# A change to a kernel

A Trainium2 kernel in Tile. Each change is traced through the code before it is run; then its result is given, and at the end why.

## The inputs

From the reference program:

~~~python
D_MODEL = 1024
BATCH = 1
SEQ = 1024
DEPTH = 1
D_INNER = 2 * D_MODEL
D_ATTN = D_INNER // 2
D_SSM = D_INNER - D_ATTN
SB_HEAD_DIM = 64
SB_HEADS = D_ATTN // SB_HEAD_DIM
SSM_HEAD_DIM = 64
SSM_HEADS = D_SSM // SSM_HEAD_DIM
SSM_GROUPS = 2
SSM_STATE = 128
CONV_WIDTH = 4
SSD_CHUNK = 128
Q_BLOCK = 128
NORM_EPS = 1e-6
D_XBC = D_SSM + 2 * SSM_GROUPS * SSM_STATE
D_PROJ = 4 * D_ATTN + D_XBC + SSM_HEADS + D_SSM
DT_MIN = 1e-3
DT_MAX = 1e-1
kernel_name = "hybrid_stickbreak_ssd_layer"
_drawn_inputs = setup_inputs
def setup_inputs(seed: int = 0) -> dict:
    key = jax.random.key(seed)
    ks = jax.random.split(key, 16)
    f = jnp.float32
    nrm = jax.random.normal
    x = nrm(ks[0], (BATCH, SEQ, D_MODEL), f)
    c = nrm(ks[1], (BATCH, D_MODEL), f)
    w_ada = nrm(ks[2], (DEPTH, D_MODEL, 3 * D_MODEL), f) * D_MODEL ** -0.5
    b_ada = 0.02 * nrm(ks[3], (DEPTH, 3 * D_MODEL), f)
    norm_in_gain = 1.0 + 0.1 * nrm(ks[4], (DEPTH, D_MODEL), f)
    w_in = nrm(ks[5], (DEPTH, D_MODEL, D_PROJ), f) * D_MODEL ** -0.5
    conv_w = nrm(ks[6], (DEPTH, CONV_WIDTH, D_XBC), f) * CONV_WIDTH ** -0.5
    conv_b = 0.02 * nrm(ks[7], (DEPTH, D_XBC), f)
    dt0 = jnp.exp(jax.random.uniform(ks[8], (DEPTH, SSM_HEADS), f, math.log(DT_MIN), math.log(DT_MAX)))
    dt_bias = dt0 + jnp.log(-jnp.expm1(-dt0))
    a_log = jnp.log(jax.random.uniform(ks[9], (DEPTH, SSM_HEADS), f, 1.0, 16.0))
    d_skip = 1.0 + 0.1 * nrm(ks[10], (DEPTH, SSM_HEADS), f)
    sb_norm_gain = 1.0 + 0.1 * nrm(ks[11], (DEPTH, D_ATTN), f)
    ssm_norm_gain = 1.0 + 0.1 * nrm(ks[12], (DEPTH, D_SSM), f)
    w_out = nrm(ks[13], (DEPTH, D_INNER, D_MODEL), f) * D_INNER ** -0.5
    norm_f_gain = 1.0 + 0.1 * nrm(ks[14], (D_MODEL,), f)
    return {"x": x, "c": c, "w_ada": w_ada, "b_ada": b_ada, "norm_in_gain": norm_in_gain,
            "w_in": w_in, "conv_w": conv_w, "conv_b": conv_b, "dt_bias": dt_bias,
            "a_log": a_log, "d_skip": d_skip, "sb_norm_gain": sb_norm_gain,
            "ssm_norm_gain": ssm_norm_gain, "w_out": w_out, "norm_f_gain": norm_f_gain}
def setup_inputs(seed=0):
    import zlib
    import numpy as np
    out = dict(_drawn_inputs(seed))
    spreads = {}
    factors = {'conv_b': 7.982, 'd_skip': 4.35}
    for name, (base, spread) in spreads.items():
        noise = np.random.default_rng([zlib.crc32(name.encode()), seed]).standard_normal(out[name].shape)
        drawn = base * np.exp(spread * noise) if base else spread * noise
        out[name] = jnp.asarray(drawn.astype(out[name].dtype))
    for name, factor in factors.items():
        out[name] = (out[name] * factor).astype(out[name].dtype)
    return out
~~~

## The kernel

This version passes the check below.

~~~python
from contextlib import ExitStack
import concourse.bass as bass
import concourse.tile as tile
from concourse import mybir
from concourse.masks import make_identity
from concourse._compat import with_exitstack
F32 = mybir.dt.float32
F32R = mybir.dt.float32r
AF = mybir.ActivationFunctionType
ALU = mybir.AluOpType
AX = mybir.AxisListType
P = 128
S = 1024
D = 1024
KT = 8
TB = 8
HALF = 512
DP = 6672
EPS = 1e-6
C_Q, C_K, C_V, C_Z, C_XBC, C_DT, C_ZS = 0, 1024, 2048, 3072, 4096, 5632, 5648
@with_exitstack
def hybrid_layer_kernel(
    ctx: ExitStack,
    tc: tile.TileContext,
    x: bass.AP,
    c: bass.AP,
    w_ada: bass.AP,
    b_ada: bass.AP,
    norm_in_gain: bass.AP,
    w_in: bass.AP,
    conv_w: bass.AP,
    conv_b: bass.AP,
    dt_bias: bass.AP,
    a_log: bass.AP,
    d_skip: bass.AP,
    sb_norm_gain: bass.AP,
    ssm_norm_gain: bass.AP,
    w_out: bass.AP,
    norm_f_gain: bass.AP,
    out: bass.AP,
):
    nc = tc.nc
    V, A, G, T, SP = nc.vector, nc.scalar, nc.gpsimd, nc.tensor, nc.sync
    cp = ctx.enter_context(tc.tile_pool(name="cp", bufs=1))
    hp = ctx.enter_context(tc.tile_pool(name="hp", bufs=1))
    wp = ctx.enter_context(tc.tile_pool(name="wp", bufs=2))
    sp = ctx.enter_context(tc.tile_pool(name="sp", bufs=2))
    dr = ctx.enter_context(tc.tile_pool(name="dr", bufs=1, space=bass.MemoryType.DRAM))
    pj = ctx.enter_context(tc.tile_pool(name="pj", bufs=3, space=bass.MemoryType.PSUM))
    pz = ctx.enter_context(tc.tile_pool(name="pz", bufs=2, space=bass.MemoryType.PSUM))
    pt = ctx.enter_context(tc.tile_pool(name="pt", bufs=2, space=bass.MemoryType.PSUM))
    pv = ctx.enter_context(tc.tile_pool(name="pv", bufs=1, space=bass.MemoryType.PSUM))
    uid = [0]
    def mk(pool, tag, shape, dtype=F32, bufs=None):
        uid[0] += 1
        kw = {} if bufs is None else {"bufs": bufs}
        return pool.tile(shape, dtype, tag=tag, name=f"{tag}_{uid[0]}", **kw)
    def const(name, shape, dtype=F32):
        return cp.tile(shape, dtype, tag=name, name=name)
    def big(dtype=F32):
        return mk(sp, "big", [P, S], dtype, bufs=8)
    def bank(pool, tag):
        return mk(pool, tag, [P, HALF])
    rows = mk(sp, "cbm", [P, 2, P], bufs=2)[:, 0, :]
    G.memset(rows, 0.0)
    A.dma_start(rows[0:8, :], c.rearrange("o (k p) -> (o k) p", p=P))
    A.dma_start(rows[8:24, :], b_ada[:, 0:2048].rearrange("o (k p) -> (o k) p", p=P))
    A.dma_start(rows[24:32, :], norm_in_gain.rearrange("o (k p) -> (o k) p", p=P))
    A.dma_start(rows[32:80, :], conv_w.rearrange("o t (k p) -> (o t k) p", p=P))
    A.dma_start(rows[80:92, :], conv_b.rearrange("o (k p) -> (o k) p", p=P))
    A.dma_start(rows[92:100, :], sb_norm_gain.rearrange("o (k p) -> (o k) p", p=P))
    A.dma_start(rows[100:108, :], ssm_norm_gain.rearrange("o (k p) -> (o k) p", p=P))
    dsk = const("dsk", [8, 2])
    A.dma_start(dsk, d_skip.rearrange("o (k e) -> (o k) e", e=2))
    dsk_rows = const("dsk_rows", [8, P])
    V.tensor_copy(dsk_rows.rearrange("k (e r) -> k e r", e=2),
                  dsk.unsqueeze(2).broadcast_to([8, 2, 64]))
    dtb = const("dtb", [P, 16])
    A.dma_start(dtb, dt_bias.broadcast_to([P, 16]))
    alog = const("alog", [P, 16])
    A.dma_start(alog, a_log.broadcast_to([P, 16]))
    ident = const("ident", [P, P])
    make_identity(nc, ident)
    ones = const("ones", [P, P])
    G.memset(ones, 1.0)
    tri = const("tri", [P, P])
    G.affine_select(out=tri, in_=ones, compare_op=ALU.is_ge, fill=0.0, base=0,
                    pattern=[[1, P]], channel_multiplier=-1)
    trigt = mk(sp, "cbm", [P, 2, P], bufs=2)[:, 0, :]
    G.affine_select(out=trigt, in_=ones, compare_op=ALU.is_gt, fill=0.0, base=0,
                    pattern=[[-1, P]], channel_multiplier=1)
    eps_t = const("eps_t", [P, 2])
    G.memset(eps_t[:, 0:1], EPS)
    G.memset(eps_t[:, 1:2], 4.0 * EPS)
    pr = bank(pv, "pv")
    T.transpose(pr[:, :P], rows, ident)
    cols = const("cols", [P, P])
    V.tensor_copy(cols, pr[:, :P])
    pr = bank(pv, "pv")
    T.transpose(pr[:, :8], dsk_rows, ident[0:8, 0:8])
    dcol = const("dcol", [P, 8])
    V.tensor_copy(dcol, pr[:, :8])
    cw = const("cw", [P, 60])
    V.tensor_scalar_mul(cw, cols[:, 32:92], 0.5)
    cact = const("cact", [P, 8])
    A.activation(cact, cols[:, 0:8], AF.Tanh, scale=0.5)
    V.scalar_tensor_tensor(cact, cact, 1.0, cols[:, 0:8], op0=ALU.add, op1=ALU.mult)
    V.tensor_scalar_mul(cact, cact, 0.5)
    aneg = const("aneg", [P, 16])
    A.activation(aneg, alog, AF.Exp)
    V.tensor_scalar_mul(aneg, aneg, -1.0)
    def run(gen):
        for _ in gen:
            pass
    def chain(*gens):
        for g_ in gens:
            yield from g_
    def weave(*parts, until_first=False):
        live = [[g_, tot, 0.0] for g_, tot in parts]
        head = live[0]
        while live if not until_first else head in live:
            it = min(live, key=lambda z: z[2] / z[1])
            try:
                it[2] += next(it[0])
            except StopIteration:
                live.remove(it)
    h_hi, h_lo = [None] * KT, [None] * KT
    def split_w(raw, hi_ap, lo_ap):
        A.copy(hi_ap, raw)
        G.tensor_tensor(lo_ap, raw, hi_ap.bitcast(F32), op=ALU.subtract)
    def wtile(dtype, tag):
        return mk(wp, tag, [P, S], dtype)
    def load_f(col):
        raw = wtile(F32, "raw")
        SP.dma_start(raw[:, :KT * P].rearrange("p (k f) -> p k f", f=P),
                     w_in[0][:, col:col + P].rearrange("(k p) f -> p k f", p=P))
        return raw
    def split_f(raw):
        n = KT * P
        whi, wlo = wtile(F32R, "whi"), wtile(F32R, "wlo")
        split_w(raw[:, :n], whi[:, :n], wlo[:, :n])
        return whi, wlo
    def mm_f(ps, whi, wlo, k):
        ws = slice(k * P, (k + 1) * P)
        for n, (w, h) in enumerate(((whi, h_hi[k]), (whi, h_lo[k]), (wlo, h_hi[k]))):
            for b in range(2):
                T.matmul(ps[b], w[:, ws], h[:, b * HALF:(b + 1) * HALF],
                         start=(k == 0 and n == 0), stop=(k == KT - 1 and n == 2))
    def inproj_f(col, res):
        whi, wlo = split_f(load_f(col))
        ps = [bank(pj, "pj"), bank(pj, "pj")]
        for k in range(KT):
            mm_f(ps, whi, wlo, k)
            yield 1.3
        res.append(ps)
    def inproj_v(vc, with_dt, v_tiles, dt_raw):
        n = 272 if with_dt else 256
        wts = {}
        for k0, k1 in (((0, 3), (3, 6), (6, 8)) if with_dt else ((0, 4), (4, 8))):
            nk = k1 - k0
            if k0 < 6:
                raw, whi, wlo = wtile(F32, "raw"), wtile(F32R, "whi"), wtile(F32R, "wlo")
            else:
                raw = mk(sp, "th", [P, S], bufs=1)
                whi, wlo = mk(sp, "yo", [P, S], F32R, bufs=2), mk(sp, "yo", [P, S], F32R, bufs=2)
            rv = raw[:, :nk * n].rearrange("p (k f) -> p k f", f=n)
            rs = slice(k0 * P, k1 * P)
            SP.dma_start(rv[:, :, :256], w_in[0][rs, C_V + vc * 256:C_V + (vc + 1) * 256]
                         .rearrange("(k p) f -> p k f", p=P))
            if with_dt:
                SP.dma_start(rv[:, :, 256:272], w_in[0][rs, C_DT:C_DT + 16]
                             .rearrange("(k p) f -> p k f", p=P))
            split_w(raw[:, :nk * n], whi[:, :nk * n], wlo[:, :nk * n])
            for k in range(k0, k1):
                wts[k] = (whi, wlo, slice((k - k0) * n, (k - k0 + 1) * n))
        for i in range(TB):
            ps = bank(pj, "pj")
            ts_ = slice(i * P, (i + 1) * P)
            for k in range(KT):
                whi, wlo, ws = wts[k]
                T.matmul(ps[:, :n], h_hi[k][:, ts_], whi[:, ws], start=(k == 0), stop=False)
                T.matmul(ps[:, :n], h_hi[k][:, ts_], wlo[:, ws], start=False, stop=False)
                T.matmul(ps[:, :n], h_lo[k][:, ts_], whi[:, ws], start=False, stop=(k == KT - 1))
            for j in range(2):
                A.copy(v_tiles[j][:, i * P:(i + 1) * P], ps[:, j * P:(j + 1) * P])
            if with_dt:
                V.tensor_tensor(dt_raw[:, i, :], ps[:, 256:272], dtb, op=ALU.add)
            yield 2.6
    def v_alloc():
        return [mk(sp, "v", [P, S], bufs=3) for _ in range(2)]
    xt = []
    ssq = const("ssq", [P, TB])
    rstd = const("rstd", [P, TB])
    for i in range(TB):
        t = big()
        SP.dma_start(t, x[0, i * P:(i + 1) * P, :])
        xt.append(t)
    def aw_tile(k, s):
        n = 2 * k + s
        if n < 8:
            tag = f"h{'hl'[s]}{7 - k}"
            return hp.tile([P, KT, P], F32, tag=tag, name=f"aw{n}")
        tag, bufs = (("bc", 4), ("v", 3), ("bc", 4), ("v", 3), ("bc", 4), ("v", 3), ("bc", 4), ("be", 3))[n - 8]
        return mk(sp, tag, [P, KT, P], bufs=bufs)
    aws = []
    first = []
    for k in range(KT):
        pair = []
        for s in range(2):
            aw = aw_tile(k, s)
            SP.dma_start(aw, w_ada[0][:, s * D + k * P:s * D + (k + 1) * P]
                         .rearrange("(k p) f -> p k f", p=P))
            pair.append(aw)
        aws.append(pair)
        if k < 2:
            first.append(load_f(C_XBC + (10 if k == 0 else 8) * P))
    for i in range(TB):
        junk = mk(sp, "om", [P, 1028], bufs=2)
        A.activation(junk[:, :S], xt[i], AF.Square, accum_out=ssq[:, i:i + 1])
        A.activation(rstd[:, i:i + 1], ssq[:, i:i + 1], AF.Sqrt, scale=1.0 / D, bias=eps_t[:, 0:1])
        V.reciprocal(rstd[:, i:i + 1], rstd[:, i:i + 1])
        V.tensor_scalar_mul(xt[i], xt[i], rstd[:, i:i + 1])
    shc = const("shc", [P, 8])
    gsc = const("gsc", [P, 8])
    for n in range(2):
        whi, wlo = mk(sp, "sq", [P, S], F32R, bufs=2), mk(sp, "be", [P, S], F32R, bufs=3)
        split_w(first[n], whi, wlo)
        first[n] = (whi, wlo)
    ps_c = [bank(pj, "pj"), bank(pj, "pj")]
    ps_b = [bank(pj, "pj"), bank(pz, "pz")]
    for k in range(KT):
        pa = bank(pv, "pv")
        for kk in range(KT):
            T.matmul(pa[:, 1:2], aws[k][1][:, kk, :], cact[:, kk:kk + 1],
                     start=(kk == 0), stop=(kk == KT - 1))
        acc = mk(sp, "cd", [P, P], bufs=2)
        V.tensor_scalar_mul(acc, aws[k][0][:, 0, :], cact[:, 0:1])
        for kk in range(1, KT):
            V.scalar_tensor_tensor(acc, aws[k][0][:, kk, :], cact[:, kk:kk + 1], acc,
                                   op0=ALU.mult, op1=ALU.add)
        T.matmul(pa[:, 0:1], acc, ones[:, 0:1], start=True, stop=True)
        V.tensor_tensor(shc[:, k:k + 1], pa[:, 0:1], cols[:, 8 + k:9 + k], op=ALU.add)
        V.tensor_tensor(gsc[:, k:k + 1], pa[:, 1:2], cols[:, 16 + k:17 + k], op=ALU.add)
        V.tensor_scalar(gsc[:, k:k + 1], gsc[:, k:k + 1], 1.0, cols[:, 24 + k:25 + k],
                        op0=ALU.add, op1=ALU.mult)
        hh = hp.tile([P, S], F32R, tag=f"hh{k}", name=f"hh{k}")
        hl = hp.tile([P, S], F32R, tag=f"hl{k}", name=f"hl{k}")
        hf = mk(sp, "at", [P, S], bufs=2)
        for hb in range(2):
            ptt = bank(pt, "pt")
            for q in range(4):
                i = hb * 4 + q
                T.transpose(ptt[:, q * P:(q + 1) * P], xt[i][:, k * P:(k + 1) * P], ident)
            sl = slice(hb * HALF, (hb + 1) * HALF)
            A.activation(hf[:, sl], ptt, AF.Identity, scale=gsc[:, k:k + 1], bias=shc[:, k:k + 1])
        V.tensor_copy(hh, hf)
        V.tensor_tensor(hl, hf, hh.bitcast(F32), op=ALU.subtract)
        h_hi[k], h_lo[k] = hh, hl
        mm_f(ps_c, *first[0], k)
        mm_f(ps_b, *first[1], k)
    def conv_post(j, ps, dst):
        u = mk(sp, "om", [P, 1028], bufs=2)
        G.memset(u[:, 0:3], 0.0)
        for b in range(2):
            A.copy(u[:, 3 + b * HALF:3 + (b + 1) * HALF], ps[b])
        V.tensor_scalar(dst, u[:, 3:3 + S], cw[:, 36 + j:37 + j], cw[:, 48 + j:49 + j],
                        op0=ALU.mult, op1=ALU.add)
        for tap in range(2, -1, -1):
            V.scalar_tensor_tensor(dst, u[:, tap:tap + S], cw[:, 12 * tap + j:12 * tap + j + 1],
                                   dst, op0=ALU.mult, op1=ALU.add)
        th = mk(sp, "th", [P, S], bufs=1)
        A.activation(th, dst, AF.Tanh)
        V.scalar_tensor_tensor(dst, th, 1.0, dst, op0=ALU.add, op1=ALU.mult)
    def conv_tile(j, dst):
        res = []
        yield from inproj_f(C_XBC + j * P, res)
        conv_post(j, res[0], dst)
    u_d = dr.tile([KT, P, S], F32, tag="u_d", name="u_d")
    y_d = dr.tile([KT, P, S], F32, tag="y_d", name="y_d")
    sq_s = mk(sp, "sq", [P, S], bufs=2)
    xs = [None] * 8
    Cg, Bg = [None, None], [None, None]
    Cg[0] = mk(sp, "bc", [P, S], bufs=4)
    Bg[0] = mk(sp, "bc", [P, S], bufs=4)
    conv_post(10, ps_c, Cg[0])
    conv_post(8, ps_b, Bg[0])
    v_cur = v_alloc()
    tmp3 = mk(sp, "st", [P, 4, P], bufs=2)
    dt_raw = tmp3[:, 3, :].rearrange("p (i h) -> p i h", h=16)
    run(inproj_v(0, True, v_cur, dt_raw))
    def xs_tiles(js):
        for j in js:
            xs[j] = big()
            yield from conv_tile(j, xs[j])
    def bc_tiles(g):
        Cg[g] = mk(sp, "bc", [P, S], bufs=4)
        yield from conv_tile(10 + g, Cg[g])
        Bg[g] = mk(sp, "bc", [P, S], bufs=4)
        yield from conv_tile(8 + g, Bg[g])
    dt_f = dt_raw.rearrange("p i h -> p (i h)")
    ex = tmp3[:, 0, :]
    V.scalar_tensor_tensor(ex, dt_f, -1.0, dt_f, op0=ALU.mult, op1=ALU.min)
    A.activation(ex, ex, AF.Exp)
    den = tmp3[:, 1, :]
    V.tensor_scalar_add(den, ex, 2.0)
    V.reciprocal(den, den)
    V.tensor_tensor(ex, ex, den, op=ALU.mult)
    usq = den
    V.tensor_tensor(usq, ex, ex, op=ALU.mult)
    ser = tmp3[:, 2, :]
    NT = 10
    V.tensor_scalar(ser, usq, 1.0 / (2 * NT + 1), 1.0 / (2 * NT - 1), op0=ALU.mult, op1=ALU.add)
    for n in range(NT - 2, -1, -1):
        V.tensor_tensor(ser, ser, usq, op=ALU.mult)
        V.tensor_scalar_add(ser, ser, 1.0 / (2 * n + 1))
    V.tensor_tensor(ser, ser, ex, op=ALU.mult)
    dt_t = const("dt_t", [P, TB, 16])
    dt_tf = dt_t.rearrange("p i h -> p (i h)")
    V.tensor_scalar(dt_tf, dt_f, 0.0, None, op0=ALU.max)
    V.scalar_tensor_tensor(dt_tf, ser, 2.0, dt_tf, op0=ALU.mult, op1=ALU.add)
    ld = tmp3[:, 1, :].rearrange("p (i h) -> p i h", h=16)
    ldf = ld.rearrange("p i h -> p (i h)")
    V.tensor_tensor(ld, dt_t, aneg.unsqueeze(1).broadcast_to([P, TB, 16]), op=ALU.mult)
    pr = bank(pt, "pt")
    T.matmul(pr[:, 0:P], tri, ldf, start=True, stop=True)
    T.matmul(pr[:, P:2 * P], trigt, ldf, start=True, stop=True)
    T.matmul(pr[:, 2 * P:3 * P], ldf, tri, start=True, stop=True)
    acum = const("acum", [P, TB, 16])
    V.tensor_copy(acum.rearrange("p i h -> p (i h)"), pr[:, 0:P])
    dte = const("dte", [P, TB, 16])
    A.activation(dte.rearrange("p i h -> p (i h)"), pr[:, P:2 * P], AF.Exp)
    acT = mk(sp, "cbm", [P, 2, P], bufs=2)[:, 0, :]
    V.tensor_copy(acT, pr[:, 2 * P:3 * P])
    acT_d = dr.tile([P, P], F32, tag="acT_d", name="acT_d")
    A.dma_start(acT_d, acT)
    run(xs_tiles(range(0, 4)))
    def ssd_group(g):
        Ct, Bt = Cg[g], Bg[g]
        st = None
        hs = slice(8 * g, 8 * g + 8)
        for ch in range(TB):
            ts_ = slice(ch * P, (ch + 1) * P)
            abc = mk(sp, "be", [P, 8, P], bufs=3)
            r0 = ch * 16 + 8 * g
            A.dma_start(abc, acT_d[r0:r0 + 8, :].unsqueeze(0).broadcast_to([P, 8, P]))
            m = mk(sp, "at", [P, 8, P], bufs=2)
            for h in range(8):
                V.tensor_scalar(m[:, h, :], abc[:, h, :], acum[:, ch, 8 * g + h:8 * g + h + 1], 0.0,
                                op0=ALU.subtract, op1=ALU.min)
            A.activation(m, m, AF.Exp)
            A.activation(abc, abc, AF.Exp)
            cd = mk(sp, "cd", [P, P], bufs=2)[:, 0:8]
            V.tensor_copy(cd, abc[:, :, P - 1])
            pc = bank(pt, "pt")
            T.matmul(pc[:, 0:P], Bt[:, ts_], Ct[:, ts_], start=True, stop=True)
            T.transpose(pc[:, P:2 * P], Bt[:, ts_], ident)
            cbm = mk(sp, "cbm", [P, 2, P], bufs=2)
            V.tensor_tensor(cbm[:, 0, :], pc[:, 0:P], tri, op=ALU.mult)
            V.tensor_copy(cbm[:, 1, :], pc[:, P:2 * P])
            V.tensor_tensor(m, m, cbm[:, 0:1, :].broadcast_to([P, 8, P]), op=ALU.mult)
            px = bank(pt, "pt")
            for j in range(4):
                T.transpose(px[:, j * P:(j + 1) * P], xs[4 * g + j][:, ts_], ident)
            xd = mk(sp, "yo", [P, 2, 8, 64], bufs=2)
            V.tensor_tensor(xd[:, 0], px.rearrange("p (h r) -> p h r", r=64),
                            dt_t[:, ch, hs].unsqueeze(2).broadcast_to([P, 8, 64]), op=ALU.mult)
            py = bank(pz, "pz")
            if ch > 0:
                G.tensor_tensor(abc, abc, Ct[:, ts_].unsqueeze(1).broadcast_to([P, 8, P]), op=ALU.mult)
            for j in range(4):
                for e in range(2):
                    h = 2 * j + e
                    po = py[64 * e:64 * e + 64, j * P:(j + 1) * P]
                    T.matmul(po, xd[:, 0, h, :], m[:, h, :], start=True, stop=(ch == 0))
                if ch > 0:
                    for e in range(2):
                        h = 2 * j + e
                        po = py[64 * e:64 * e + 64, j * P:(j + 1) * P]
                        T.matmul(po, st[:, h, :], abc[:, h, :], start=False, stop=True)
            for j in range(4):
                jj = 4 * g + j
                V.scalar_tensor_tensor(xs[jj][:, ts_], xs[jj][:, ts_], dcol[:, jj:jj + 1],
                                       py[:, j * P:(j + 1) * P], op0=ALU.mult, op1=ALU.add)
            if ch < TB - 1:
                G.tensor_tensor(xd[:, 1], xd[:, 0],
                                dte[:, ch, hs].unsqueeze(2).broadcast_to([P, 8, 64]), op=ALU.mult)
                pst = bank(pv, "pv")
                T.matmul(pst, cbm[:, 1, :], xd[:, 1].rearrange("p h r -> p (h r)"), start=True, stop=True)
                nst = mk(sp, "st", [P, 8, 64], bufs=2)
                psv = pst.rearrange("p (h r) -> p h r", r=64)
                if ch == 0:
                    V.tensor_copy(nst, psv)
                else:
                    V.tensor_tensor(nst, st, cd.unsqueeze(2).broadcast_to([P, 8, 64]), op=ALU.mult)
                    V.tensor_tensor(nst, nst, psv, op=ALU.add)
                st = nst
            yield 3.4
    def gate_ssm(j):
        res = []
        yield from inproj_f(C_ZS + j * P, res)
        ps = res[0]
        th = mk(sp, "th", [P, S], bufs=1)
        for b in range(2):
            sl = slice(b * HALF, (b + 1) * HALF)
            A.activation(th[:, sl], ps[b], AF.Tanh, scale=0.5)
            V.scalar_tensor_tensor(th[:, sl], th[:, sl], 1.0, ps[b], op0=ALU.add, op1=ALU.mult)
        V.tensor_tensor(xs[j], xs[j], th, op=ALU.mult)
        SP.dma_start(u_d[j], xs[j])
        if j == 0:
            A.activation(sq_s, xs[j], AF.Square)
        else:
            sq = mk(sp, "om", [P, 1028], bufs=2)
            A.activation(sq[:, :S], xs[j], AF.Square)
            G.tensor_tensor(sq_s, sq_s, sq[:, :S], op=ALU.add)
    def row_rstd(sq, eps_i, name):
        pr_ = bank(pt, "pt")
        for i in range(TB):
            T.matmul(pr_[:, i:i + 1], sq[:, i * P:(i + 1) * P], ones[:, 0:1], start=True, stop=True)
        r = const(name, [P, TB])
        A.activation(r, pr_[:, 0:TB], AF.Sqrt, scale=1.0 / D, bias=eps_t[:, eps_i:eps_i + 1])
        V.reciprocal(r, r)
        return r
    sq_a_box = []
    def chunks(w):
        if w <= 512:
            return [(0, max(w, 256))]
        if w == 640:
            return [(0, 384), (384, 256)]
        return [(0, 512), (512, w - 512)] if w != 768 else [(0, 512), (512, 256)]
    def qk(p, box):
        qs, k1 = [None, None], [None, None]
        res = []
        yield from inproj_f(C_Q + p * P, res)
        ps = res.pop()
        for e in range(2):
            qs[e] = big(F32R)
        for b in range(2):
            sl = slice(b * HALF, (b + 1) * HALF)
            for e in range(2):
                lo, hi = 64 * e, 64 * e + 64
                ol, oh = 64 * (1 - e), 64 * (1 - e) + 64
                A.copy(qs[e][lo:hi, sl], ps[b][lo:hi, :])
                V.tensor_tensor(qs[e][ol:oh, sl], ps[b][lo:hi, :], qs[e][lo:hi, sl].bitcast(F32),
                                op=ALU.subtract)
        yield from inproj_f(C_K + p * P, res)
        ps = res.pop()
        k2 = mk(sp, "bc", [P, S], F32R, bufs=4)
        for e in range(2):
            k1[e] = big(F32R)
        for b in range(2):
            sl = slice(b * HALF, (b + 1) * HALF)
            for e in range(2):
                lo, hi = 64 * e, 64 * e + 64
                ol, oh = 64 * (1 - e), 64 * (1 - e) + 64
                A.copy(k1[e][lo:hi, sl], ps[b][lo:hi, :])
                V.tensor_copy(k1[e][ol:oh, sl], ps[b][lo:hi, :])
                V.tensor_tensor(k2[lo:hi, sl], ps[b][lo:hi, :], k1[e][lo:hi, sl].bitcast(F32),
                                op=ALU.subtract)
        box[p] = (qs, k1, k2)
    zgs = {}
    def zgate(p):
        res = []
        yield from inproj_f(C_Z + p * P, res)
        ps = res.pop()
        zg = mk(sp, "bc", [P, S], bufs=4)
        for b in range(2):
            sl = slice(b * HALF, (b + 1) * HALF)
            A.activation(zg[:, sl], ps[b], AF.Tanh, scale=0.5)
            V.scalar_tensor_tensor(zg[:, sl], zg[:, sl], 1.0, ps[b], op0=ALU.add, op1=ALU.mult)
        V.tensor_scalar(zg, zg, cols[:, 92 + p:93 + p], 0.5, op0=ALU.mult, op1=ALU.mult)
        zgs[p] = zg
    def attn_block(pav, qs, k1, k2, v_t, i, q):
        W = (i + 1) * P
        ats = []
        for e in range(2):
            lo, hi = 64 * e, 64 * e + 64
            be = mk(sp, "be", [P, S], bufs=3)
            om = mk(sp, "om", [P, 1028], bufs=2)
            G.memset(om[:, W:W + 1], 1.0)
            for (c0, cw_) in chunks(W):
                pzt = bank(pz, "pz")
                T.matmul(pzt[:, :cw_], qs[e][:, i * P:(i + 1) * P], k1[e][:, c0:c0 + cw_],
                         start=True, stop=False)
                T.matmul(pzt[:, :cw_], qs[e][lo:hi, i * P:(i + 1) * P], k2[lo:hi, c0:c0 + cw_],
                         start=False, stop=True)
                use = min(cw_, W - c0)
                A.activation(be[:, c0:c0 + use], pzt[:, :use], AF.Sigmoid, scale=0.125)
                A.activation(om[:, c0:c0 + use], pzt[:, :use], AF.Sigmoid, scale=-0.125)
            G.affine_select(out=be[:, W - P:W], in_=be[:, W - P:W], compare_op=ALU.is_gt,
                            fill=0.0, base=0, pattern=[[-1, P]], channel_multiplier=1)
            G.affine_select(out=om[:, W - P:W], in_=om[:, W - P:W], compare_op=ALU.is_gt,
                            fill=1.0, base=0, pattern=[[-1, P]], channel_multiplier=1)
            omr = om[:, 0:W][:, ::-1]
            V.tensor_tensor_scan(omr, omr, omr, 1.0, op0=ALU.mult, op1=ALU.bypass)
            V.tensor_tensor(be[:, :W], be[:, :W], om[:, 1:W + 1], op=ALU.mult)
            at = mk(sp, "at", [P, S], bufs=2)
            for j0 in range(0, i + 1, 4):
                j1 = min(i + 1, j0 + 4)
                ptt = bank(pt, "pt")
                for j in range(j0, j1):
                    T.transpose(ptt[:, (j - j0) * P:(j - j0 + 1) * P], be[:, j * P:(j + 1) * P], ident)
                if e == 0:
                    A.copy(at[:, j0 * P:j1 * P], ptt[:, :(j1 - j0) * P])
                else:
                    V.tensor_copy(at[:, j0 * P:j1 * P], ptt[:, :(j1 - j0) * P])
            ats.append(at)
            yield 0.35 * (i + 1)
        for j in range(i + 1):
            for e in range(2):
                T.matmul(pav[64 * e:64 * e + 64, q * P:(q + 1) * P],
                         v_t[:, j * P + 64 * e:j * P + 64 * e + 64],
                         ats[e][:, j * P:(j + 1) * P], start=(j == 0), stop=(j == i))
        yield 0.001
    def attn(p, box, v_t):
        qs, k1, k2 = box.pop(p)
        yo = mk(sp, "yo", [P, S], bufs=2)
        if p == 0:
            sq_a_box.append(mk(sp, "sq", [P, S], bufs=2))
        sq_a = sq_a_box[0]
        for hb in (1, 0):
            pav = bank(pv, "pv")
            for q in (3, 2, 1, 0):
                yield from attn_block(pav, qs, k1, k2, v_t, 4 * hb + q, q)
            sl = slice(hb * HALF, (hb + 1) * HALF)
            if p == 0:
                A.activation(sq_a[:, sl], pav, AF.Square)
            else:
                sq = mk(sp, "th", [P, S], bufs=1)
                A.activation(sq[:, sl], pav, AF.Square)
                G.tensor_tensor(sq_a[:, sl], sq_a[:, sl], sq[:, sl], op=ALU.add)
            V.tensor_tensor(yo[:, sl], pav, zgs[p][:, sl], op=ALU.mult)
        SP.dma_start(y_d[p], yo)
    row = {}
    def gate_row():
        gate_b = mk(sp, "sq", [P, S], bufs=2)
        for k in range(KT):
            gw = wtile(F32, "raw")
            SP.dma_start(gw[:, :D], w_ada[0][k * P:(k + 1) * P, 2048:3072])
            if k == 0:
                V.tensor_scalar_mul(gate_b, gw[:, :D], cact[:, 0:1])
            else:
                V.scalar_tensor_tensor(gate_b, gw[:, :D], cact[:, k:k + 1], gate_b,
                                       op0=ALU.mult, op1=ALU.add)
            yield 0.3
        gw = wtile(F32, "raw")
        SP.dma_start(gw[0:1, :D], b_ada[:, 2048:3072])
        V.tensor_tensor(gate_b[0:1, :], gate_b[0:1, :], gw[0:1, :D], op=ALU.add)
        for b in range(2):
            sl = slice(b * HALF, (b + 1) * HALF)
            pg = bank(pj, "pj")
            T.matmul(pg, ones, gate_b[:, sl], start=True, stop=True)
            V.tensor_copy(gate_b[:, sl], pg)
        yield 1.7
        row["gate"] = gate_b
    def load_wout(base, hi_t, lo_t):
        for k in range(KT):
            raw = wtile(F32, "raw")
            SP.dma_start(raw[:, :D], w_out[0][base + k * P:base + (k + 1) * P, :])
            A.copy(hi_t[k], raw[:, :D])
            (G if k % 2 else V).tensor_tensor(lo_t[k], raw[:, :D], hi_t[k].bitcast(F32), op=ALU.subtract)
    def load_y(src, i, gain):
        yr = mk(sp, "at", [P, KT, P], bufs=2) if gain is None else mk(sp, "big", [P, KT, P], bufs=8)
        SP.dma_start(yr, src[:, :, i * P:(i + 1) * P].rearrange("k p t -> p k t"))
        if gain is not None:
            G.tensor_tensor(yr, yr, cols[:, gain:gain + 8].unsqueeze(2).broadcast_to([P, KT, P]), op=ALU.mult)
        yh = wtile(F32R, "whi")[:, :S]
        yl = wtile(F32R, "wlo")[:, :S]
        yf = yr.rearrange("p k t -> p (k t)")
        A.copy(yh, yf)
        V.tensor_tensor(yl, yf, yh.bitcast(F32), op=ALU.subtract)
        return yh, yl
    def outproj(yh, yl, w_h, w_l, res):
        ps = [bank(pj, "pj"), bank(pj, "pj")]
        for k in range(KT):
            ks = slice(k * P, (k + 1) * P)
            for n, (y, w) in enumerate(((yh, w_h[k]), (yh, w_l[k]), (yl, w_h[k]))):
                for b in range(2):
                    T.matmul(ps[b], y[:, ks], w[:, b * HALF:(b + 1) * HALF],
                             start=(k == 0 and n == 0), stop=(k == KT - 1 and n == 2))
            yield 1.3
        res.append(ps)
    t2_d = dr.tile([TB, P, D], F32, tag="t2_d", name="t2_d")
    def out_ssm():
        wo_h = [hp.tile([P, S], F32R, tag=f"hh{k}", name=f"woh{k}") for k in range(KT)]
        wo_l = [hp.tile([P, S], F32R, tag=f"hl{k}", name=f"wol{k}") for k in range(KT)]
        load_wout(1024, wo_h, wo_l)
        for i in range(TB):
            yh, yl = load_y(u_d, i, 100)
            res = []
            yield from outproj(yh, yl, wo_h, wo_l, res)
            ps = res[0]
            t2 = mk(sp, "bc", [P, S], bufs=4)
            SP.dma_start(t2, x[0, i * P:(i + 1) * P, :])
            t3 = mk(sp, "th", [P, S], bufs=1)
            for b in range(2):
                sl = slice(b * HALF, (b + 1) * HALF)
                V.scalar_tensor_tensor(t3[:, sl], ps[b], r_s[:, i:i + 1], row["gate"][:, sl],
                                       op0=ALU.mult, op1=ALU.mult)
            G.tensor_tensor(t2, t2, t3, op=ALU.add)
            SP.dma_start(t2_d[i], t2)
    weave((ssd_group(0), 27.0), (chain(bc_tiles(1), xs_tiles(range(4, 8))), 62.0))
    box = {}
    weave((ssd_group(1), 27.0), (chain(*[gate_ssm(j) for j in range(4)], qk(0, box)), 63.0))
    weave((attn(0, box, v_cur[0]), 25.0),
          (chain(zgate(0), *[gate_ssm(j) for j in range(4, 8)], qk(1, box)), 73.0))
    r_s = row_rstd(sq_s, 1, "r_s")
    for p in range(1, 7):
        v_here = v_cur[p % 2]
        parts, tot = [zgate(p)], 31.0
        if p % 2 == 1:
            v_cur = v_alloc()
            parts.append(inproj_v((p + 1) // 2, False, v_cur, None))
            tot += 21.0
        if p == 2:
            parts.append(gate_row())
            tot += 4.0
        parts.append(qk(p + 1, box))
        weave((attn(p, box, v_here), 25.0), (chain(*parts), tot))
    tail = chain(zgate(7), out_ssm())
    weave((attn(7, box, v_cur[1]), 12.0), (tail, 93.0), until_first=True)
    r_a = row_rstd(sq_a_box[0], 0, "r_a")
    gf_b = mk(sp, "v", [P, S], bufs=3)
    SP.dma_start(gf_b, norm_f_gain.unsqueeze(0).broadcast_to([P, D]))
    slots = [("big", 8)] * 8 + [("bc", 4)] * 4 + [("be", 3)] * 3 + [("v", 3)]
    wa = [mk(sp, t_, [P, S], F32R, bufs=n_) for t_, n_ in slots]
    wa_h, wa_l = wa[0::2], wa[1::2]
    load_wout(0, wa_h, wa_l)
    run(tail)
    fs = const("fs", [P, TB])
    for i in range(TB):
        yh, yl = load_y(y_d, i, None)
        res = []
        run(outproj(yh, yl, wa_h, wa_l, res))
        ps = res[0]
        t2 = mk(sp, "om", [P, 1028], bufs=2)[:, :S]
        SP.dma_start(t2, t2_d[i])
        r = mk(sp, "yo", [P, S], bufs=2)
        for b in range(2):
            sl = slice(b * HALF, (b + 1) * HALF)
            V.scalar_tensor_tensor(r[:, sl], ps[b], r_a[:, i:i + 1], row["gate"][:, sl],
                                   op0=ALU.mult, op1=ALU.mult)
        V.tensor_tensor(r, r, t2, op=ALU.add)
        sq = mk(sp, "th", [P, S], bufs=1)
        A.activation(sq, r, AF.Square, accum_out=fs[:, i:i + 1])
        A.activation(fs[:, i:i + 1], fs[:, i:i + 1], AF.Sqrt, scale=1.0 / D, bias=eps_t[:, 0:1])
        V.reciprocal(fs[:, i:i + 1], fs[:, i:i + 1])
        V.scalar_tensor_tensor(r, r, fs[:, i:i + 1], gf_b, op0=ALU.mult, op1=ALU.mult)
        SP.dma_start(out[0, i * P:(i + 1) * P, :], r)
_INS = ["x", "c", "w_ada", "b_ada", "norm_in_gain", "w_in", "conv_w", "conv_b", "dt_bias", "a_log",
        "d_skip", "sb_norm_gain", "ssm_norm_gain", "w_out", "norm_f_gain"]
_OUTS = [((1, S, D), "float32")]
def kernel(**inputs):
    import numpy as _np
    import concourse.bacc as _bacc
    import concourse.tile as _tile
    from concourse import mybir as _mybir
    from concourse.bass_utils import run_bass_kernel_spmd as _run
    nc = _bacc.Bacc("TRN2", target_bir_lowering=False, num_devices=1)
    arrays, args = {}, []
    for name in _INS:
        a = _np.ascontiguousarray(inputs[name])
        arrays[f"in_{name}_dram"] = a
        args.append(nc.dram_tensor(f"in_{name}_dram", a.shape, _mybir.dt.from_np(a.dtype), kind="ExternalInput").ap())
    for i, (shape, dtype) in enumerate(_OUTS):
        dt = _mybir.dt.from_np(_np.dtype(dtype))
        args.append(nc.dram_tensor(f"out_{i}_dram", shape, dt, kind="ExternalOutput").ap())
    with _tile.TileContext(nc, schedule_with_timeline_sim=True) as tc:
        hybrid_layer_kernel(tc, *args)
    r = _run(nc, [arrays], core_ids=[0])
    got = tuple(r.results[0][f"out_{i}_dram"] for i in range(len(_OUTS)))
    return got[0]
~~~

## The check

Each version is built for the chip and then run in the instruction-level simulator with its race detector on. The run must end, and the outputs must be finite and agree with the reference within bounds. A version can fail by a data race, a semaphore race, a deadlock, NaN or inf, wrong values, a read of memory that it has not written, or a refusal by the build. The simulator fills memory that was never written with NaN and refuses most reads of bytes that still belong to an earlier tile. Tile gives a tile its slot at its first write; tiles of one tag take their slots in the order in which the code first writes them, while other ready work may be reordered; a deadlock over slots is found when the kernel is built.

## Change 1, to the kernel above

~~~diff
--- before.py
+++ after.py
@@ -63,22 +63,22 @@
         return mk(pool, tag, [P, HALF])
     rows = mk(sp, "cbm", [P, 2, P], bufs=2)[:, 0, :]
     G.memset(rows, 0.0)
-    A.dma_start(rows[0:8, :], c.rearrange("o (k p) -> (o k) p", p=P))
-    A.dma_start(rows[8:24, :], b_ada[:, 0:2048].rearrange("o (k p) -> (o k) p", p=P))
-    A.dma_start(rows[24:32, :], norm_in_gain.rearrange("o (k p) -> (o k) p", p=P))
-    A.dma_start(rows[32:80, :], conv_w.rearrange("o t (k p) -> (o t k) p", p=P))
-    A.dma_start(rows[80:92, :], conv_b.rearrange("o (k p) -> (o k) p", p=P))
-    A.dma_start(rows[92:100, :], sb_norm_gain.rearrange("o (k p) -> (o k) p", p=P))
-    A.dma_start(rows[100:108, :], ssm_norm_gain.rearrange("o (k p) -> (o k) p", p=P))
+    G.dma_start(rows[0:8, :], c.rearrange("o (k p) -> (o k) p", p=P))
+    G.dma_start(rows[8:24, :], b_ada[:, 0:2048].rearrange("o (k p) -> (o k) p", p=P))
+    G.dma_start(rows[24:32, :], norm_in_gain.rearrange("o (k p) -> (o k) p", p=P))
+    G.dma_start(rows[32:80, :], conv_w.rearrange("o t (k p) -> (o t k) p", p=P))
+    G.dma_start(rows[80:92, :], conv_b.rearrange("o (k p) -> (o k) p", p=P))
+    G.dma_start(rows[92:100, :], sb_norm_gain.rearrange("o (k p) -> (o k) p", p=P))
+    G.dma_start(rows[100:108, :], ssm_norm_gain.rearrange("o (k p) -> (o k) p", p=P))
     dsk = const("dsk", [8, 2])
-    A.dma_start(dsk, d_skip.rearrange("o (k e) -> (o k) e", e=2))
+    G.dma_start(dsk, d_skip.rearrange("o (k e) -> (o k) e", e=2))
     dsk_rows = const("dsk_rows", [8, P])
     V.tensor_copy(dsk_rows.rearrange("k (e r) -> k e r", e=2),
                   dsk.unsqueeze(2).broadcast_to([8, 2, 64]))
     dtb = const("dtb", [P, 16])
-    A.dma_start(dtb, dt_bias.broadcast_to([P, 16]))
+    G.dma_start(dtb, dt_bias.broadcast_to([P, 16]))
     alog = const("alog", [P, 16])
-    A.dma_start(alog, a_log.broadcast_to([P, 16]))
+    G.dma_start(alog, a_log.broadcast_to([P, 16]))
     ident = const("ident", [P, P])
     make_identity(nc, ident)
     ones = const("ones", [P, P])
@@ -130,10 +130,11 @@
         G.tensor_tensor(lo_ap, raw, hi_ap.bitcast(F32), op=ALU.subtract)
     def wtile(dtype, tag):
         return mk(wp, tag, [P, S], dtype)
+    last_w = [None]
     def load_f(col):
         raw = wtile(F32, "raw")
-        SP.dma_start(raw[:, :KT * P].rearrange("p (k f) -> p k f", f=P),
-                     w_in[0][:, col:col + P].rearrange("(k p) f -> p k f", p=P))
+        last_w[0] = SP.dma_start(raw[:, :KT * P].rearrange("p (k f) -> p k f", f=P),
+                                 w_in[0][:, col:col + P].rearrange("(k p) f -> p k f", p=P))
         return raw
     def split_f(raw):
         n = KT * P
@@ -254,7 +255,7 @@
             sl = slice(hb * HALF, (hb + 1) * HALF)
             A.activation(hf[:, sl], ptt, AF.Identity, scale=gsc[:, k:k + 1], bias=shc[:, k:k + 1])
         V.tensor_copy(hh, hf)
-        V.tensor_tensor(hl, hf, hh.bitcast(F32), op=ALU.subtract)
+        G.tensor_tensor(hl, hf, hh.bitcast(F32), op=ALU.subtract)
         h_hi[k], h_lo[k] = hh, hl
         mm_f(ps_c, *first[0], k)
         mm_f(ps_b, *first[1], k)
@@ -511,7 +512,7 @@
                          v_t[:, j * P + 64 * e:j * P + 64 * e + 64],
                          ats[e][:, j * P:(j + 1) * P], start=(j == 0), stop=(j == i))
         yield 0.001
-    def attn(p, box, v_t):
+    def attn(p, box, v_t, late=False):
         qs, k1, k2 = box.pop(p)
         yo = mk(sp, "yo", [P, S], bufs=2)
         if p == 0:
@@ -528,8 +529,19 @@
                 sq = mk(sp, "th", [P, S], bufs=1)
                 A.activation(sq[:, sl], pav, AF.Square)
                 G.tensor_tensor(sq_a[:, sl], sq_a[:, sl], sq[:, sl], op=ALU.add)
-            V.tensor_tensor(yo[:, sl], pav, zgs[p][:, sl], op=ALU.mult)
-        SP.dma_start(y_d[p], yo)
+            if late:
+                A.copy(yo[:, sl], pav)
+            else:
+                V.tensor_tensor(yo[:, sl], pav, zgs[p][:, sl], op=ALU.mult)
+        if late:
+            yos[p] = yo
+        else:
+            SP.dma_start(y_d[p], yo)
+    yos = {}
+    def gate_late(p):
+        yield from zgate(p)
+        V.tensor_tensor(yos[p], yos[p], zgs[p], op=ALU.mult)
+        SP.dma_start(y_d[p], yos[p])
     row = {}
     def gate_row():
         gate_b = mk(sp, "sq", [P, S], bufs=2)
@@ -552,9 +564,9 @@
             V.tensor_copy(gate_b[:, sl], pg)
         yield 1.7
         row["gate"] = gate_b
-    def load_wout(base, hi_t, lo_t):
+    def load_wout(base, hi_t, lo_t, tags=("raw",)):
         for k in range(KT):
-            raw = wtile(F32, "raw")
+            raw = wtile(F32, tags[k % len(tags)])
             SP.dma_start(raw[:, :D], w_out[0][base + k * P:base + (k + 1) * P, :])
             A.copy(hi_t[k], raw[:, :D])
             (G if k % 2 else V).tensor_tensor(lo_t[k], raw[:, :D], hi_t[k].bitcast(F32), op=ALU.subtract)
@@ -583,14 +595,17 @@
     def out_ssm():
         wo_h = [hp.tile([P, S], F32R, tag=f"hh{k}", name=f"woh{k}") for k in range(KT)]
         wo_l = [hp.tile([P, S], F32R, tag=f"hl{k}", name=f"wol{k}") for k in range(KT)]
-        load_wout(1024, wo_h, wo_l)
+        with tc.issue_after(last_w[0].ins):
+            load_wout(1024, wo_h, wo_l, ("raw", "whi", "wlo"))
         for i in range(TB):
-            yh, yl = load_y(u_d, i, 100)
+            with tc.issue_after(last_w[0].ins):
+                yh, yl = load_y(u_d, i, 100)
             res = []
             yield from outproj(yh, yl, wo_h, wo_l, res)
             ps = res[0]
             t2 = mk(sp, "bc", [P, S], bufs=4)
-            SP.dma_start(t2, x[0, i * P:(i + 1) * P, :])
+            with tc.issue_after(last_w[0].ins):
+                SP.dma_start(t2, x[0, i * P:(i + 1) * P, :])
             t3 = mk(sp, "th", [P, S], bufs=1)
             for b in range(2):
                 sl = slice(b * HALF, (b + 1) * HALF)
@@ -606,7 +621,7 @@
     r_s = row_rstd(sq_s, 1, "r_s")
     for p in range(1, 7):
         v_here = v_cur[p % 2]
-        parts, tot = [zgate(p)], 31.0
+        parts, tot = ([zgate(p)], 31.0) if p < 6 else ([], 21.0)
         if p % 2 == 1:
             v_cur = v_alloc()
             parts.append(inproj_v((p + 1) // 2, False, v_cur, None))
@@ -615,16 +630,17 @@
             parts.append(gate_row())
             tot += 4.0
         parts.append(qk(p + 1, box))
-        weave((attn(p, box, v_here), 25.0), (chain(*parts), tot))
-    tail = chain(zgate(7), out_ssm())
-    weave((attn(7, box, v_cur[1]), 12.0), (tail, 93.0), until_first=True)
+        weave((attn(p, box, v_here, p == 6), 25.0), (chain(*parts), tot))
+    tail = chain(gate_late(6), zgate(7), out_ssm())
+    weave((attn(7, box, v_cur[1]), 55.0), (tail, 104.0), until_first=True)
     r_a = row_rstd(sq_a_box[0], 0, "r_a")
     gf_b = mk(sp, "v", [P, S], bufs=3)
     SP.dma_start(gf_b, norm_f_gain.unsqueeze(0).broadcast_to([P, D]))
     slots = [("big", 8)] * 8 + [("bc", 4)] * 4 + [("be", 3)] * 3 + [("v", 3)]
     wa = [mk(sp, t_, [P, S], F32R, bufs=n_) for t_, n_ in slots]
     wa_h, wa_l = wa[0::2], wa[1::2]
-    load_wout(0, wa_h, wa_l)
+    with tc.issue_after(last_w[0].ins):
+        load_wout(0, wa_h, wa_l)
     run(tail)
     fs = const("fs", [P, TB])
     for i in range(TB):
@@ -633,6 +649,7 @@
         run(outproj(yh, yl, wa_h, wa_l, res))
         ps = res[0]
         t2 = mk(sp, "om", [P, 1028], bufs=2)[:, :S]
+        V.tensor_copy(t2[:, 0:1], r_a[:, i:i + 1])
         SP.dma_start(t2, t2_d[i])
         r = mk(sp, "yo", [P, S], bufs=2)
         for b in range(2):
~~~

### Trace

1. The diff, hunk by hunk.
 - The small loads of `rows` (tag `cbm`), `dsk`, `dtb` and `alog` move from `A.dma_start` to `G.dma_start`.
 - `load_f` stores its DMA in `last_w[0]`; tag `raw` is unchanged.
 - The subtract that makes `hl` moves from V to G.
 - `attn` gains `late`: it copies `pav` into `yo` and leaves the gate to `gate_late`, using tags `yo` (2) and `bc` (4).
 - `load_wout` gains `tags`; the SSM half rotates `raw`, `whi`, `wlo`.
 - `issue_after(last_w[0].ins)` wraps loads in `out_ssm` and the final `load_wout(0, ...)`.
 - The loop drops `zgate(6)`; the tail becomes `chain(gate_late(6), zgate(7), out_ssm())`.
 - The last weave's weights go from 12.0 and 93.0 to 55.0 and 104.0.
 - The final loop writes `t2[:, 0:1]` before its load.

2. Small loads on G. Is a G DMA legal, and is `rows` covered? These are plain fp32 DRAM to SBUF copies, and the Trainium skill's DMA page lists DMAs issued from GpSimd as SWDGE, direct ones included. `G.memset(rows, 0.0)` covers all 128 rows and the DMAs then fill 0 to 107. Tile tracks the overlap and places the semaphores, so the transpose sees every byte written.

3. `hl` on G. Its operands `hf`, `hh.bitcast(F32)` and `hl` are all SBUF tiles, so the rule that GpSimd cannot reach PSUM is not touched. `split_w` has the same operand types and the same F32R output. The matmuls read `hl` after a tracked write. This closes.

4. Late gate for p=6. Who writes `zgs[6]` and `yos[6]` before their reads? `attn(6, ..., True)` writes both halves of `yo` through `A.copy(yo[:, sl], pav)` and sets `yos[6]` at its end. The weave at p=6 runs both parts to completion. `gate_late(6)` is first advanced in the next weave, when `yos` is defined, and `yield from zgate(p)` fills `zgs[6]` before the product. In tag `yo`, slots are held by `yos[6]` and by attn(7)'s `yo`, two of two. The next `yo` claim is `r` in the final loop, after both have been stored to `y_d`. In tag `bc`, the sequence is k2(6), k2(7), zg(6), zg(7), then `t2`; k2(6) is free after attn(6) and zg(6) after the gate. No cycle appears here.

5. Is `zgs[7]` set before `attn(7)` reads it? That read comes after four blocks, at attn progress 0.7·(8+7+6+5)=18.2, or 18.2/55=0.33. By then the tail stands near 0.33·104=34, beyond the 20.8 of `gate_late` and `zgate`. It is set.

6. `load_wout` with `tags`. For k=0..7 the tags run raw, whi, wlo, raw, whi, wlo, raw, whi. Each tile is 4 KiB per partition, as F32 or as F32R, and is released after its copy and its subtract. The earlier users are zgate(7)'s splits, whose matmuls precede it in code. `wo_h[k]` takes tag `hh{k}` when zgate(7)'s matmuls on `h_hi[k]` are done. No wait points forward.

7. `issue_after`. It adds ordering only for instructions on SP, behind the latest `load_f` DMA. When `out_ssm` starts, that is the load for zgate(7), traced earlier. Every edge therefore points backward in code, and that load waits for an earlier `raw` slot. This closes.

8. The weave weights. Where does the tail stand when the head ends? `weave(..., until_first=True)` advances the part with the smaller `z[2] / z[1]` and stops when the head ends. attn(7) yields 2·0.35·(i+1) for i=7..0, that is 0.7·36=25.2, plus 8·0.001. The tail yields 8·1.3=10.4 for each projection and each `outproj`: 10.4+10.4+8·10.4=104.
 - Before: the tail was 93.6 over weight 93, about 1.0, while the head ended at 25.2/12=2.1. The tail was exhausted first, so the later `run(tail)` did nothing.
 - After: the head ends at 25.2/55=0.458, when the tail has yielded about 0.458·104=47.7. Subtracting 20.8 leaves 26.9, which is two blocks (20.8) and about 6 of block i=2. Blocks 0 and 1 are complete, block 2 is partway through its `outproj`, and blocks 3 to 7 have not begun.

9. Does anything conflict with a suspended tail? The lines after the weave are `slots = [("big", 8)] * 8 + [("bc", 4)] * 4 + ...`, then `load_wout(0, wa_h, wa_l)`, then `run(tail)`. The `wa` tiles take all 8 `big` slots and all 4 `bc` slots, with first writes in `load_wout`. Their last readers are the matmuls of `outproj(yh, yl, wa_h, wa_l, res)` for i=0..7 in the final loop, so they are released only after its last trip.
 - `run(tail)` resumes block 2, whose `t2 = mk(sp, "bc", ...)` is first written by its DMA, a fifth `bc` claim behind four held `wa` tiles.
 - Block 3 then calls `load_y(u_d, i, 100)`, which makes `mk(sp, "big", [P, KT, P], bufs=8)`, a ninth `big` claim.

10. Can the final loop run ahead and free `wa`? Its `outproj` needs `bank(pj, "pj")`, 3 slots claimed in code order. Blocks 3 to 7 of the tail come earlier in that order, and their first matmul needs `yh`, made from the blocked `big` tile. The `whi` and `wlo` claims of the final `load_y` also stand behind those of block 3. So block 3 waits for `wa`, `wa` waits for the final loop, and the final loop waits for block 3. This cycle does not depend on timing.

11. The extra `V.tensor_copy(t2[:, 0:1], r_a[:, i:i + 1])` writes one column that the tracked DMA then overwrites, so values are unaffected.

12. Weighing. Steps 2 to 7 and 11 close. Step 10 is certain on every schedule, because the weights fix where the tail is suspended, and a slot cycle is found when the kernel is built. The forecast is a deadlock over slots of `big` and `bc`, met before any value is computed.

Verdict before the run: it deadlocks (chance of passing: 4 in 100).

### Result

The version deadlocked.

~~~text
DeadlockException: Deadlock detected!
Tile big_1490_9549 (needed by I-9550, InstDMACopy from kernel.py::575) is waiting for a slot of tag 'big' of pool 'sp' (bufs=8); all of that tag's slots are held by big_1464_9476, big_1465_9477, big_1466_9478, big_1467_9479, big_1468_9480, big_1469_9481, big_1470_9482, big_1471_9483.
Tile bc_1488_9542 (needed by I-9543, InstDMACopy from kernel.py::608) is waiting for a slot of tag 'bc' of pool 'sp' (bufs=4); all of that tag's slots are held by bc_1472_9484, bc_1473_9485, bc_1474_9486, bc_1475_9487.
Tile om_1546_10064 (needed by I-10065, InstTensorCopy from kernel.py::652) is waiting for a slot of tag 'om' of pool 'sp' (bufs=2); all of that tag's slots are held by om_1530_9926, om_1538_9995.
Tile at_1541_10008 (needed by I-10009, InstDMACopy from kernel.py::575) is waiting for a slot of tag 'at' of pool 'sp' (bufs=2); all of that tag's slots are held by at_1525_9870, at_1533_9939.
If the tiles on a line above must be live at the same time, raise bufs= for their tag or give some of them another tag.
  line 684, in kernel: with _tile.TileContext(nc, schedule_with_timeline_sim=True) as tc:
~~~

## Trying a fix

Steps 8 to 10 found this. The message's eight `big` holders and four `bc` holders are the `wa` tiles. `big_1490_9549` is the gained `yr` of `load_y`, and `bc_1488_9542` is `t2`, both in the resumed `out_ssm`. The `om` and `at` lines belong to the final loop. `run(tail)` has to precede the claims of `wa`.

~~~diff
--- before.py
+++ after.py
@@ -637,4 +637,5 @@
     gf_b = mk(sp, "v", [P, S], bufs=3)
     SP.dma_start(gf_b, norm_f_gain.unsqueeze(0).broadcast_to([P, D]))
+    run(tail)
     slots = [("big", 8)] * 8 + [("bc", 4)] * 4 + [("be", 3)] * 3 + [("v", 3)]
     wa = [mk(sp, t_, [P, S], F32R, bufs=n_) for t_, n_ in slots]
@@ -642,5 +643,4 @@
     with tc.issue_after(last_w[0].ins):
         load_wout(0, wa_h, wa_l)
-    run(tail)
     fs = const("fs", [P, TB])
     for i in range(TB):
~~~

Every `big` and `bc` claim of the tail now comes before the 8 and 4 claims of `wa`, and each is released by work traced before them. `r_a` and `gf_b` stay put: `pt` is released at once, and tag `v` holds only `gf_b` and one `wa` tile of its 3 slots. No tile is added. What remains is a fault hidden behind the build stop, such as one in the GpSimd loads or the `issue_after` edges; that risk looks small. Chance of passing: 88 in 100.

The patched version passed the check.

The pass confirms that the slot cycle is gone and that the build stop hid no second fault; the patched version was not run on a chip. The patch cures the fault by moving one call, and adds no tile or slot; the `wa` tiles now take their `big` and `bc` slots after the tail's tiles. It gives up tracing the attention half's `load_wout(0, wa_h, wa_l)` ahead of the resumed SSM blocks. The weights 55.0 and 104.0 stay, and so does every other hunk of the change. No hunk was tested alone.

## Why change 1 failed

The check's statement gives the rule: tiles of one tag are first written in code order, so a tile that finds its tag full waits for an earlier tile's last use. That use must not itself stand behind the waiting tile.

Before the change, the weights 12.0 and 93.0 exhausted the tail inside the weave. `run(tail)` had nothing left to claim, and its place after `load_wout(0, wa_h, wa_l)` did no harm.

On a chip. The build stops while the instructions are being ordered, so no program exists and nothing reaches a chip.

The trace in hindsight. The forecast of a deadlock was right, and steps 8 to 10 decided it. The failing run left the values of steps 2, 3 and 11 untested, since the build stopped before any was computed. The patched version keeps those hunks and passed, so they hold together under the check, though none was tested alone.

To carry over. When a change alters the weights of an interleaving that stops early, recompute where the suspended generator stands, and check that tiles claimed before it resumes do not fill a tag it still needs while their release waits behind it.
